# A change to a kernel

A Trainium2 kernel in raw Bass. Each change is traced through the code before it is run; then its result is given, and at the end why.

## The inputs

From the reference program:

~~~python
D_MODEL = 1024
BATCH = 1
SEQ = 512
DEPTH = 2
GRID_W = 64
CTX_LEN = 256
N_MIXERS = 2
N_LAYERS_A = (DEPTH + N_MIXERS - 1) // N_MIXERS
N_LAYERS_B = DEPTH // N_MIXERS
N_MOD = 6
NORM_EPS = 1e-6
CHUNK = 128
GMLP_WIDTH = 2 * D_MODEL
GMLP_GROUP_CH = 128
GMLP_GROUPS = GMLP_WIDTH // GMLP_GROUP_CH
LN_EPS = 1e-5
RWKV_HEAD = 64
RWKV_HEADS = D_MODEL // RWKV_HEAD
DECAY_LORA = 64
AAA_LORA = 64
GATE_LORA = 160
GN_EPS = 64e-5
N_DIR = 2
N_GROUPS = 4
EXPERTS_PER_GROUP = 8
N_EXPERTS = N_GROUPS * EXPERTS_PER_GROUP
EXPERT_HIDDEN = 512
TOP_K = 2
MOE_BLOCK = 128
HEAD_DIM = 64
BLOCK = 128
A_HEADS = 8
A_KV_HEADS = 2
A_WINDOW = 128
B_HEADS = 8
B_CONFIGS = ((128, 1), (512, 4), (2048, 16))
NUM_BUCKETS = 32
MAX_DISTANCE = 2048
C_HEADS = 16
C_Q_RANK = 256
C_KV_RANK = 128
C_NOPE = 64
C_ROPE = 32
C_V = 64
ROPE_THETA = 10000.0
EPS = 1e-6
A_WIDTH = A_HEADS * HEAD_DIM
A_KV_WIDTH = A_KV_HEADS * HEAD_DIM
B_WIDTH = B_HEADS * HEAD_DIM
AB_WIDTH = A_WIDTH + B_WIDTH
def setup_inputs(seed=0):
    out = dict(first_inputs(seed))
    for name, value in second_inputs(seed + 1).items():
        if name != "x":
            out[name + "_2"] = value
    return out
def setup_inputs(seed=0):
    import zlib
    import numpy as np
    out = dict(_drawn_inputs(seed))
    spreads = {}
    factors = {'ga_b_in': 4.689,
     'ga_ln_g': 3.171,
     'ga_ln_b': 8.0,
     'ga_b_out': 4.057,
     'rw_w1': 6.46,
     'rw_w2': 7.443,
     'rw_a1': 2.755,
     'rw_k_k': 2.849,
     'rw_ln_g': 2.81,
     'rw_ln_b': 8.0,
     'moe_b_grp': 4.407,
     'moe_b_exp': 7.235,
     'norm_w_2': 8.0,
     'ab_sinks_2': 8.0,
     'c_q_norm_2': 8.0,
     'c_kv_norm_2': 8.0,
     'final_norm_2': 2.817}
    for name, (base, spread) in spreads.items():
        noise = np.random.default_rng([zlib.crc32(name.encode()), seed]).standard_normal(out[name].shape)
        drawn = base * np.exp(spread * noise) if base else spread * noise
        out[name] = jnp.asarray(drawn.astype(out[name].dtype))
    for name, factor in factors.items():
        out[name] = (out[name] * factor).astype(out[name].dtype)
    return out
~~~

## The kernel

This version passes the check below. Parts that the changes do not touch are left out, as marked.

~~~python
from contextlib import ExitStack, contextmanager
import numpy as np
import concourse.bass as bass
from concourse import mybir
P = 128
F32 = mybir.dt.float32
I32 = mybir.dt.int32
U32 = mybir.dt.uint32
ALU = mybir.AluOpType
ACT = mybir.ActivationFunctionType
AX = mybir.AxisListType.X
D = 1024
# ... lines 13 to 21 left out
NEG = -1.0e30
HALF = 512
# ... lines 24 to 56 left out
def side_by_side(parts):
    where, cols, at = {}, [], 0
    for k, v in parts.items():
        where[k] = (at, v.shape[1])
        at += v.shape[1]
        cols.append(np.asarray(v, np.float32))
    return where, np.ascontiguousarray(np.concatenate(cols, 1))
def constants():
    i, j = np.meshgrid(np.arange(P), np.arange(P), indexing="ij")
    return side_by_side({"ident": i == j, "before": i < j, "ones": np.ones((P, P)), "iota": np.tile(np.arange(P), (P, 1)),
# ... lines 67 to 84 left out
CHUNK = 64
# ... lines 86 to 90 left out
class Core:
    def __init__(self, nc, held, ins):
        self.nc, self.ins = nc, ins
        sb = lambda name, shape, dt=F32: held.enter_context(nc.sbuf_tensor(name, shape, dt))
        self.x = sb("x_tokens", [P, NTA, D])
        self.const = sb("const_cols", [P, CONST.shape[1]])
        self.ps = held.enter_context(nc.psum_tensor("banks", [P, 8, HALF], F32))
# ... lines 98 to 102 left out
    def c(self, name, parts=P):
        at, n = WHERE[name]
        return self.const[0:parts, at:at + n]
# ... lines 106 to 111 left out
def load_start(core, c_cols):
    nc, ins = core.nc, core.ins
    FIRST = 2
    with ExitStack() as held:
        sb = lambda name, shape, dt=F32: held.enter_context(nc.sbuf_tensor(name, shape, dt))
# ... lines 117 to 124 left out
        with nc.Block() as block:
# ... lines 126 to 148 left out
            def _(pe):
                pe.wait_ge(silu_done, 1)
                pe.wait_ge(const_in, 16)
                for k in range(KD):
                    last = pe.transpose(core.ps[:, 0, 2 * k:2 * k + 2], c_rows[:, k * P:(k + 1) * P], core.c("ident", 2)[:, 0:2])
# ... lines 154 to 177 left out
def norm_turn(core, tiles, gains, shifts, eps, hT, keep=None, loads=None, router=None):
# ... lines 179 to 185 left out
    with ExitStack() as held:
        sb = lambda name, shape, dt=F32: held.enter_context(nc.sbuf_tensor(f"{name}_{tag}", shape, dt))
# ... lines 188 to 198 left out
        with nc.Block() as block:
# ... lines 200 to 226 left out
                def evacuate(j):
                    dve.wait_ge(turned, 2 * j + 1)
                    dve.tensor_copy(hT[:, 0:4, tiles[j] * P:(tiles[j] + 1) * P],
                                    core.ps[:, 2 * (j % 2), :].rearrange("p (k c) -> p k c", k=4)).then_inc(moved_low, 1)
                for j, t in enumerate(tiles):
                    if j >= deep:
                        dve.wait_ge(turned, 2 * (j - deep + 1))
                        if keep is not None:
                            dve.wait_ge(kept[j % deep], 16 * (j // deep))
                    g, s = place[name(gains[j])], shifts[j]
                    dve.wait_ge(rooted, j + 1)
                    chain(dve.reciprocal(rs[:, j:j + 1], rs[:, j:j + 1]))
                    dve.wait_ge(spread_in[g], 16)
                    if s is not None:
                        dve.wait_ge(spread_in[place[name(s)]], 16)
                    op = dve.scalar_tensor_tensor(h[:, j % deep, :], core.x[:, t, :], rs[:, j:j + 1], spread[:, g, :], ALU.mult, ALU.mult)
                    if s is not None:
                        chain(op)
                        op = dve.tensor_tensor(h[:, j % deep, :], h[:, j % deep, :], spread[:, place[name(s)], :], ALU.add)
                    op.then_inc(h_ready, 1)
                    if j >= 1:
                        evacuate(j - 1)
                evacuate(n - 1)
            @block.tensor
            def _(pe):
                def logits(j):
                    wr, router_in = router
                    if j == 0:
                        pe.wait_ge(router_in, 64)
                    pe.wait_ge(moved_low, j + 1)
                    pe.wait_ge(moved_high, j + 1)
                    t = tiles[j]
                    for k in range(KD):
                        pe.matmul(core.ps[:, LOGITS, t * ROUTER:(t + 1) * ROUTER], hT[:, k, t * P:(t + 1) * P], wr[:, k, :], start=k == 0, stop=k == KD - 1)
                for j in range(n):
                    pe.wait_ge(h_ready, j + 1)
                    if j >= 2:
                        pe.wait_ge(moved_low, j - 1)
                        pe.wait_ge(moved_high, j - 1)
                    for half in range(2):
                        for k in range(4):
                            c0 = (half * 4 + k) * P
                            last = pe.transpose(core.ps[:, 2 * (j % 2) + half, k * P:(k + 1) * P], h[:, j % deep, c0:c0 + P], core.c("ident"))
                        last.then_inc(turned, 1)
                    if router is not None and j:
# ... lines 272 to 277 stand in the diff
    nc, ins = core.nc, core.ins
    w_in = ins["ga_w_in"][0].rearrange("(k p) n -> p k n", p=P)
    w_out = ins["ga_w_out"][0].rearrange("(k p) n -> p k n", p=P)
    N = 2 * W // HALF
    NU = N // 2
    TOK = TA // 2
    GB = KW // 4
    with ExitStack() as held:
        sb = lambda name, shape, dt=F32: held.enter_context(nc.sbuf_tensor(name, shape, dt))
        uT = sb("u_channels", [P, KW, TA])
        v = sb("v_tokens", [P, NTA, W])
        wring = sb("gmlp_weights", [P, 2, KD, HALF])
        b_u = sb("b_u_cols", [P, KW])
        zeros = sb("zero_rows", [P, HALF // 2])
        b_v = sb("b_v_spread", [P, W])
        ln_g = sb("ln_g_spread", [P, W])
        ln_b = b_v
        ws = sb("spatial", [P, KW, P])
        wsT = ws
        bs = sb("spatial_bias", [P, HALF])
        stats = sb("v_stats", [P, NTA, W // HALF, 6])
        mv = sb("v_mean_var", [P, NTA, 2])
        eps = sb("ln_eps", [P, NTA])
        REST = [(0, m) for m in range(2, NMOD)] + [(1, m) for m in range(NMOD)]
        WS_BANKS = (6, 7, 0, 1)
        SLOTS, UNIT, BEGIN = 4, 2, 2
        UNITS = KD // UNIT * len(REST)
        spare = uT[:, :, :].rearrange("p k t -> p (k t)")
        ada = spare[:, 0:SLOTS * UNIT * D].rearrange("p (s k n) -> p s k n", s=SLOTS, k=UNIT)
        mod = spare[:, SLOTS * UNIT * D:SLOTS * UNIT * D + len(REST) * QW].rearrange("p (m c) -> p m c", c=QW)
        gain = spare[:, SLOTS * UNIT * D + len(REST) * QW:SLOTS * UNIT * D + (len(REST) + 3) * QW].rearrange("p (m c) -> p m c", c=QW)
        GAINS = [((0, 4), ins["norm2_g"], 0), ((1, 1), ins["norm1_g"], D), ((1, 4), ins["norm2_g"], D)]
        flat = hT[:, :, :].rearrange("p k t -> p (k t)")
        b_o, gt_l, gt_c = (flat[:, n * D:(n + 1) * D] for n in range(3))
        sems = held.enter_context(signals(nc, "consts_in ln_g_in ln_b_in cols_in w0_in w1_in v_sum v_biased v_done u_sum u_done ws_turned ws_ready dve_chain varied rooted zeros_set y_cleared mod_cleared mod_bias_in ada_in0 ada_in1 ada_in2 ada_in3 ada_used mod_added mod_scaled mod_stored", core.soft))
        consts_in, ln_g_in, ln_b_in, cols_in, w0_in, w1_in, v_sum, v_biased, v_done, u_sum, u_done, ws_turned, ws_ready, chain_s, varied, rooted, zeros_set, y_cleared, mod_cleared, mod_bias_in, ada_in0, ada_in1, ada_in2, ada_in3, ada_used, mod_added, mod_scaled, mod_stored = sems
        ada_in = [ada_in0, ada_in1, ada_in2, ada_in3]
        w_arrived = [w0_in, w1_in]
        ORDER = list(range(NU, N)) + list(range(NU))
        VS = NU * NTA
        def after_step(step):
            return range(max(0, 2 * (step - BEGIN)), min(UNITS, 2 * (step - BEGIN + 1)))
        with nc.Block() as block:
            @block.sync
            def _(sp):
# ... lines 323 to 356 left out
            def _(pool):
# ... lines 358 to 362 left out
                pool.dma_start(beyond, zeros[:, :].unsqueeze(1).to_broadcast([P, beyond.shape[1], HALF // 2])).then_inc(y_cleared, 16)
                pool.wait_ge(y_cleared, 16)
            @block.tensor
            def _(pe):
# ... lines 367 to 390 left out
                for g in range(KW):
                    pe.transpose(core.ps[:, WS_BANKS[g // 4], (g % 4) * P:(g % 4 + 1) * P], ws[:, g, :], core.c("ident")).then_inc(ws_turned, 1)
# ... lines 393 to 486 left out
        with nc.Block() as block:
# ... lines 488 to 500 left out
            def _(dve):
# ... lines 502 to 509 left out
                for half in range(2):
                    dve.wait_ge(out_sum, 2 * half + 2)
                    cols = slice(half * HALF, (half + 1) * HALF)
                    for t in range(NTA):
                        y = v[:, t, cols]
                        chain(dve.tensor_tensor(y, core.ps[:, (half * NTA + t) % 8, :], b_o[:, cols], ALU.add))
                        chain(dve.tensor_tensor(y, y, (gt_l if t < NT else gt_c)[:, cols], ALU.mult))
                        dve.tensor_tensor(core.x[:, t, cols], core.x[:, t, cols], y, ALU.add).then_inc(added, 1)
# ... lines 518 to 551 left out
def moe(core, layer, nt):
# ... lines 553 to 555 left out
    with ExitStack() as held:
        sb = lambda name, shape, dt=F32: held.enter_context(nc.sbuf_tensor(f"{name}_{layer}", shape, dt))
# ... lines 558 to 595 left out
def route(core, layer, nt, nb, br, weights, index, home, beyond, load_third):
# ... lines 597 to 599 left out
    with ExitStack() as held:
        sb = lambda name, shape, dt=F32: held.enter_context(nc.sbuf_tensor(f"{name}_{layer}", shape, dt))
# ... lines 602 to 608 left out
        both = sb("both", [P, nt + 1, E])
# ... lines 610 to 623 left out
        per = lambda ap, n: ap.unsqueeze(2).to_broadcast([P, nt, n])
        over = lambda ap, n: ap.unsqueeze(1).to_broadcast([P, nt, n])
        flat = lambda ap: ap.rearrange("p a t -> p (a t)")
        with nc.Block() as block:
# ... lines 628 to 631 left out
            def _(pe):
# ... lines 633 to 635 left out
                for u in range(nt):
                    last = pe.matmul(sums[:, u + 1:, :], core.c("ones"), both[:, u, :].unsqueeze(1).to_broadcast([P, nt - u, E]), start=False, stop=u == nt - 1)
# ... lines 638 to 649 left out
            def _(dve):
# ... lines 651 to 687 left out
                dve.tensor_tensor(over_cap[:, :, :], held_by.unsqueeze(2).to_broadcast([P, E, more]), caps[:, 0:more].unsqueeze(1).to_broadcast([P, E, more]), ALU.is_gt)
                do(dve.tensor_tensor(work[:, :, :, :], pos[:, 0:nt, :].unsqueeze(1).to_broadcast([P, 2, nt, E]), one_hot[:, :, :, :], ALU.mult))
# ... lines 690 to 692 left out
                dve.tensor_tensor(past[:, :, :], where.unsqueeze(2).to_broadcast([P, 2 * nt, more]), caps[:, 0:more].unsqueeze(1).to_broadcast([P, 2 * nt, more]), ALU.is_ge)
# ... lines 694 to 700 left out
                do(dve.tensor_tensor(work[:, :, :, :], one_hot[:, :, :, :], shift.unsqueeze(1).unsqueeze(1).to_broadcast([P, 2, nt, E]), ALU.mult))
                do(dve.tensor_reduce(moved, work[:, :, :, :].rearrange("p a t e -> p (a t) e"), AX, ALU.add))
                dve.tensor_tensor(lane_hot[:, :, :], iota[:, 0:CAP].unsqueeze(1).to_broadcast([P, 2 * nt, CAP]), row.unsqueeze(2).to_broadcast([P, 2 * nt, CAP]), ALU.is_equal)
# ... lines 704 to 709 left out
                dve.tensor_tensor(owner[:, :, :], whole.unsqueeze(1).to_broadcast([P, nbb + 1, E]), iota[:, 0:nbb + 1].unsqueeze(2).to_broadcast([P, nbb + 1, E]), ALU.is_le)
# ... lines 711 to 719 left out
def experts(core, layer, h_rows, y_rows, index, wgu, wd, gate_src, up_src, down_src, gu_in, down_in, beyond, xb, next_gu, next_d):
    nc = core.nc
    ps = core.ps
# ... lines 723 to 726 left out
    with ExitStack() as held:
        sb = lambda name, shape, dt=F32: held.enter_context(nc.sbuf_tensor(f"{name}_{layer}", shape, dt))
# ... lines 729 to 738 left out
        with nc.Block() as block:
# ... lines 740 to 769 left out
            def _(pe):
                def turn_x(e):
# ... lines 772 to 775 left out
                    for k in range(KD):
                        last = pe.transpose(ps[:, X_LOW + k // 4, (k % 4) * CAP:(k % 4 + 1) * CAP], xs[:, e % 2, k * P:(k + 1) * P], core.c("ident", CAP)[:, 0:CAP])
# ... lines 778 to 786 left out
                def turn_h(e, g):
# ... lines 788 to 790 left out
                    pe.transpose(ps[:, H, g * P:(g + 1) * P], h[:, g, :], core.c("ident")).then_inc(h_turned, 1)
# ... lines 792 to 877 left out
def experts_beyond(core, layer, nt, h_rows, y_rows, index, beyond, xb, next_gu, next_d, wgu, wd, gate_src, up_src, down_src):
    nc, ps = core.nc, core.ps
# ... lines 880 to 884 left out
    with ExitStack() as held:
        sb = lambda name, shape, dt=F32: held.enter_context(nc.sbuf_tensor(f"{name}_b{layer}", shape, dt))
# ... lines 887 to 893 left out
        def block_beyond(b):
            with signals(nc, "lanes_set x_in gu_here d_here x_turned x_moved gu_sum silu_done h_ready h_turned hT_ready y_sum y_ready y_stored", core.soft) as (
                    lanes_set, x_in, gu_here, d_here, x_turned, x_moved, gu_sum, silu_done, h_ready, h_turned, hT_ready, y_sum, y_ready, y_stored):
                with nc.Block() as block:
# ... lines 898 to 919 left out
                    def _(pe):
                        for k in range(KD):
                            last = pe.transpose(ps[:, X, k * ROWS:(k + 1) * ROWS], xb[:, k * P:(k + 1) * P], core.c("ident", ROWS)[:, 0:ROWS])
# ... lines 923 to 931 left out
                        pe.transpose(ps[:, H, 0:P], h[:, :], core.c("ident")).then_inc(h_turned, 1)
# ... lines 933 to 939 left out
                    def _(act):
# ... lines 941 to 943 left out
                        for j in range(QUARTERS):
                            act.dma_start(y_blocks[j][:, bass.ds(b, 1), :], ys[strip(j), :].unsqueeze(1)).then_inc(y_stored, 16)
# ... lines 946 to 959 left out
def combine(core, layer, nt, y_rows, weights, home, next_gu, next_d):
    nc = core.nc
    with ExitStack() as held:
        sb = lambda name, shape, dt=F32: held.enter_context(nc.sbuf_tensor(f"{name}_{layer}", shape, dt))
        y = sb("y_back", [P, 2, 2, D])
        gt = sb("gate_spread", [P, 2, D])
        s = held.enter_context(signals(nc, "gate_rows_in back_in0 back_in1 y_added dve_chain", core.soft))
        gate_rows_in, y_in0, y_in1, y_added, chain_s = s
        y_in = [y_in0, y_in1]
        with nc.Block() as block:
# ... lines 970 to 977 left out
            def _(pool):
                for t in range(nt):
                    if t >= 2:
                        pool.wait_ge(y_added, t - 1)
# ... lines 982 to 984 left out
            def _(dve):
                do = Chain(dve, chain_s)
                dve.wait_ge(gate_rows_in, 32)
                for t in range(nt):
# ... lines 989 to 993 left out
                    dve.tensor_tensor(core.x[:, t, :], core.x[:, t, :], y1, ALU.add).then_inc(y_added, 1)
DIRS = 2
# ... lines 996 to 1000 left out
LEVELS = 6
PARAMS = ("mu0", "mu1", "mu2", "mu3", "mu4", "mu5", "w0_0", "w0_1", "a0_0", "a0_1", "k_k", "k_a", "r_k", "one_less_k_a")
SQRT_E = float(np.exp(-0.5))
class Turns:
    def __init__(self, names):
        self.names, self.done = names, 0
    def of(self, name, rnd):
        return rnd * len(self.names) + self.names.index(name) + 1
# ... lines 1009 to 1017 left out
def run(steps):
    for _ in steps:
        pass
def rwkv(core, layer):
    nc, ins = core.nc, core.ins
    with ExitStack() as held:
        sb = lambda name, shape, dt=F32: held.enter_context(nc.sbuf_tensor(name, shape, dt))
        dram = lambda name, shape: nc.dram_tensor(name, shape, F32, kind="Internal").ap()
# ... lines 1026 to 1034 left out
        with ExitStack() as inputs:
            here = lambda name, shape: inputs.enter_context(nc.sbuf_tensor(name, shape, F32))
# ... lines 1037 to 1040 left out
            def loads(sp):
# ... lines 1042 to 1052 left out
                for z in range(DIRS):
# ... lines 1054 to 1061 left out
def projections(core, hT, wring, small, arrived, params, tw, ta, tg, tg2, r_dram, k_dram, v_dram, x_parked):
    nc, ins = core.nc, core.ins
    ps = core.ps
    HT2 = TA // 2
    with ExitStack() as held:
        sb = lambda name, shape, dt=F32: held.enter_context(nc.sbuf_tensor(name, shape, dt))
# ... lines 1068 to 1082 left out
        with nc.Block() as block:
# ... lines 1084 to 1161 left out
            def _(pe):
# ... lines 1163 to 1189 left out
                for k in range(KD):
                    pe.wait_ge(mix_ready, KD * 3 + k + 1)
                    for bank, cols in zip(LORA_BANKS[2], (slice(0, P), slice(P, GLORA))):
                        width = cols.stop - cols.start
                        last = pe.matmul(ps[0:width, bank, :], g1[:, k, cols], mix[:, 1, k, 0:T], start=k == 0, stop=k == KD - 1)
# ... lines 1195 to 1201 left out
    def wait(self, eng, name, n):
        eng.wait_ge(self.s[name], self.i * self.PER[name] + n)
    def wait_before(self, eng, name):
        if self.i:
            eng.wait_ge(self.s[name], self.i * self.PER[name])
class PrepareRoom:
    def __init__(self, core, held, c_, params, tw, ta, bonus, r_dram, k_dram, v_dram):
        self.core, self.c_, self.params, self.tw, self.ta, self.bonus = core, c_, params, tw, ta, bonus
        self.r_dram, self.k_dram, self.v_dram = r_dram, k_dram, v_dram
        sb = lambda name, shape: held.enter_context(core.nc.sbuf_tensor(name, shape, F32))
# ... lines 1212 to 1214 left out
        self.cum, self.e_neg = sb("decay_sum", [P, DIRS, TA]), sb("exp_minus_cum", [P, DIRS, TA])
        self.lg, self.a = sb("log_decay", [P, DIRS, TA]), sb("a_gate", [P, DIRS, TA])
        self.tot = sb("decay_whole", [P, DIRS, CHUNKS])
# ... lines 1218 to 1221 left out
class Prepare(Counted):
# ... lines 1223 to 1243 left out
    def on_tensor(self, pe):
        s, ps, H2 = self.s, self.m.core.ps, TA // 2
        self.wait(pe, "lora_in", 32)
        self.wait_before(pe, "bonus_kept")
        for n, (w, src) in enumerate(((self.m.w2, self.m.tw), (self.m.a2, self.m.ta))):
            for z in range(DIRS):
# ... lines 1250 to 1263 left out
        for half in range(2):
            if half:
                self.wait(pe, "kk_unit", 1)
            for t in range(NTA // 2):
                at = slice((half * (NTA // 2) + t) * P, (half * (NTA // 2) + t + 1) * P)
                last = pe.transpose(ps[:, 7, t * P:(t + 1) * P], self.m.kk2[:, at], self.m.core.c("ident"))
# ... lines 1270 to 1277 left out
    def on_scalar(self, act):
        s, ps, H2, pc = self.s, self.m.core.ps, TA // 2, self.m.pc
# ... lines 1280 to 1282 left out
        for n, (dst, at) in enumerate(((self.m.lg, 6), (self.m.a, 8))):
            for z in range(DIRS):
# ... lines 1285 to 1296 left out
        act.activation(self.m.kk, self.m.k, ACT.Copy, scale=col("k_k")).then_inc(s["kk_scaled"], 1)
# ... lines 1298 to 1302 left out
        act.activation(self.m.kk2.rearrange("p (t h c) -> p t h c", t=NTA, h=2), self.m.norm[:, :, :].unsqueeze(3).to_broadcast([P, NTA, 2, 64]),
# ... lines 1304 to 1307 left out
        for z in range(DIRS):
# ... lines 1309 to 1319 left out
    def on_vector(self, dve):
        s, ps, H2, b, pc = self.s, self.m.core.ps, TA // 2, self.to, self.m.pc
        r, kk, kk2, km = self.m.r, self.m.kk, self.m.kk2, [self.m.km0, self.m.km1]
        by_chunk = lambda ap: ap.rearrange("p (c t) -> p c t", t=CHUNK)
        spread = lambda ap: ap.unsqueeze(2).to_broadcast([P, CHUNKS, CHUNK])
# ... lines 1325 to 1332 left out
        for z in range(DIRS):
# ... lines 1334 to 1360 left out
        for z in range(DIRS):
# ... lines 1362 to 1384 left out
    def on_pool(self, pool):
# ... lines 1386 to 1388 left out
        for z in range(DIRS):
# ... lines 1390 to 1392 left out
        for z in range(DIRS):
# ... lines 1394 to 1398 left out
        for z in range(DIRS):
# ... lines 1400 to 1405 left out
        for z in range(DIRS):
# ... lines 1407 to 1409 left out
class Scan(Counted):
    PER = {"state_set": 1, "stepped": 11, "state": 22, "read": 8, "y_added": 16, "y_turned": 1, "y_moved": 1, "y_stored": 16}
    CTX, LAT = list(range(2 * NT, 2 * NTA)), list(range(2 * NT))
    ORDER = [CTX + LAT, CTX[::-1] + LAT[::-1]]
    NC = len(CTX)
    ROW = [slice(0, 64), slice(64, 128)]
    def __init__(self, core, c, sems, b, S, f_whole, y_tokens, y_dram, read_bank):
        self.core, self.b, self.S, self.f_whole, self.y_tokens, self.y_dram = core, b, S, f_whole, y_tokens, y_dram
        self.read_bank = read_bank
        self.use(sems, c)
    def store(self, sp):
        self.wait(sp, "y_moved", 1)
        sp.dma_start(self.y_dram.rearrange("(t p) d -> p t d", p=P)[:, :, self.i * P:(self.i + 1) * P], self.y_tokens[:, :, :]).then_inc(self.s["y_stored"], 16)
    def on_tensor(self, pe):
        s, ps, b, S, NC, row = self.s, self.core.ps, self.b, self.S, self.NC, self.ROW
        shared = self.read_bank == 3
        self.wait_before(pe, "y_moved")
        for j in range(CHUNKS):
            if j:
                self.wait(pe, "state", DIRS * min(j, CHUNKS - 1))
            else:
                self.wait(pe, "state_set", 1)
                pe.wait_ge(self.f_whole, 3 * self.i + 2)
            if j == NC:
                pe.wait_ge(self.f_whole, 3 * self.i + 3)
            if shared and j > NC:
                self.wait(pe, "y_added", DIRS * (j - NC))
            if j < CHUNKS - 1:
                for z in range(DIRS):
                    ch = self.ORDER[z][j]
                    for h in range(2):
                        last = pe.matmul(ps[row[h], 3, z * CHUNK:(z + 1) * CHUNK], b["F"][row[h], z, ch, :], S[row[h], z, j % 2, :], start=True, stop=True)
                last.then_inc(s["stepped"], 1)
            if j >= NC:
                if not shared and j > NC:
                    self.wait(pe, "y_added", DIRS * (j - NC))
                for z in range(DIRS):
                    ch = self.ORDER[z][j]
                    at = slice(HALF // 2 + z * CHUNK, HALF // 2 + (z + 1) * CHUNK)
                    for h in range(2):
                        last = pe.matmul(ps[row[h], self.read_bank, at], S[row[h], z, j % 2, :], b["Q"][row[h], z, ch * CHUNK:(ch + 1) * CHUNK], start=True, stop=True)
                last.then_inc(s["read"], 1)
            yield
        self.wait(pe, "y_added", DIRS * 2 * NT)
        for t in range(NT):
            last = pe.transpose(ps[:, 3, t * P:(t + 1) * P], b["Y"][:, t * P:(t + 1) * P], self.core.c("ident"))
        last.then_inc(s["y_turned"], 1)
        yield
    def on_vector(self, dve):
        s, ps, b, S, NC = self.s, self.core.ps, self.b, self.S, self.NC
        shared = self.read_bank == 3
        dve.memset(S[:, :, :, :], 0.0).then_inc(s["state_set"], 1)
        for j in range(CHUNKS):
            if shared and j >= NC:
                self.wait(dve, "read", j - NC + 1)
            if j < CHUNKS - 1:
                self.wait(dve, "stepped", j + 1)
                for z in range(DIRS):
                    ch = self.ORDER[z][j]
                    dve.scalar_tensor_tensor(S[:, z, (j + 1) % 2, :], ps[:, 3, z * CHUNK:(z + 1) * CHUNK], b["E"][:, z, ch:ch + 1], b["G"][:, z, ch, :],
                                             ALU.mult, ALU.add).then_inc(s["state"], 1)
            if j >= NC:
                self.wait(dve, "read", j - NC + 1)
                if j > NC:
                    self.wait(dve, "y_added", DIRS * (j - NC))
                for z in range(DIRS):
                    ch = self.ORDER[z][j]
                    at = b["Y"][:, ch * CHUNK:(ch + 1) * CHUNK]
                    from_ = slice(HALF // 2 + z * CHUNK, HALF // 2 + (z + 1) * CHUNK)
                    dve.tensor_tensor(at, ps[:, self.read_bank, from_], at, ALU.add).then_inc(s["y_added"], 1)
            yield
    def on_scalar(self, act):
        self.wait(act, "y_turned", 1)
        self.wait_before(act, "y_stored")
        act.activation(self.y_tokens[:, :, :].rearrange("p t c -> p (t c)"), self.core.ps[:, 3, :], ACT.Copy).then_inc(self.s["y_moved"], 1)
def recurrence(core, params, tw, ta, bonus, r_dram, k_dram, v_dram, y_dram):
    nc, ins, ps = core.nc, core.ins, core.ps
    PAIRS = [(4, 5), (0, 1), (2, 3)]
    with ExitStack() as held:
        sb = lambda name, shape, dt=F32: held.enter_context(nc.sbuf_tensor(name, shape, dt))
        con = sb("scan_masks", [P, SCAN_CONST.shape[1]])
        sets = [{
            "AR": sb(f"a_and_r{q}", [P, DIRS, NTA, 2, P]),
            "B": sb(f"b_scaled{q}", [P, DIRS, TA]), "K": sb(f"k_scaled{q}", [P, DIRS, TA]),
            "V": sb(f"v_tokens_two_heads{q}", [P, NTA, P]),
            "E": sb(f"exp_whole{q}", [P, DIRS, CHUNKS]),
        } for q in range(2)]
        outs = [{
            "F": sb(f"state_factor{q}", [P, DIRS, CHUNKS, CHUNK]), "G": sb(f"state_addend{q}", [P, DIRS, CHUNKS, CHUNK]),
            "Q": sb(f"state_reader{q}", [P, DIRS, T]), "E": sb(f"exp_kept{q}", [P, DIRS, CHUNKS]),
            "Y": sb(f"y_channels{q}", [P, T]),
        } for q in range(2)]
        c_ = lambda name, n=1: con[:, SCAN_WHERE[name][0]:SCAN_WHERE[name][0] + n * SCAN_WHERE[name][1]]
        two = lambda name, shape: [sb(f"{name}{h}", shape) for h in range(2)]
        RB, MR = two("r_by_b", [P, 4, CHUNK]), two("m_and_rk", [P, 4, 2, CHUNK])
        L, LQ = two("l_rows", [P, 4, CHUNK]), two("l_quarters", [P, LEVELS - 1, 4, CHUNK])
# ... lines 1506 to 1509 left out
        state = sb("state", [P, DIRS, 2, CHUNK])
        y_tokens = sb("y_two_heads", [P, NT, P])
        lv = range(1, LEVELS)
        last_lv = LEVELS - 1
        beside = {1: ["RB"], 2: ["TA"], 3: ["TB", "TK"], 4: ["MV"], 5: []}
        PE = Turns(["XA", "XM", "P2"] + [x for n in lv for x in [f"Z{n}_0", f"Z{n}_1", f"XX{n}_0", f"XX{n}_1"] + beside[n]]
                   + ["WU", "Q", "G", "YC", "F"])
        DVE = Turns(["XA_0", "XA_1", "XM_0", "XM_1", "MR_0", "MR_1"] + [x for n in lv for x in [f"XX{n}_0", f"XX{n}_1"] + (["RB"] if n == 1 else [])]
                    + ["WU_1", "QG"])
        ACTS = Turns(["L_0", "L_1"] + [x for n in lv for x in [f"Z{n}_0", f"Z{n}_1"] + (beside[n] if n > 1 else [])] + ["WU_0", "YC", "F"])
        POOL = Turns([f"LQ{n}_{h}" for n in lv for h in range(2)])
        named = held.enter_context(signals(nc, " ".join(["products by_dve by_act by_pool f_whole const_in"] + list(Scan.PER) + list(Prepare.PER))))
        products, by_dve, by_act, by_pool, f_whole, const_in = named[:6]
# ... lines 1523 to 1526 left out
        scan = [Scan(core, c, scan_s, outs[c % 2], state, f_whole, y_tokens, y_dram, 3 if c < KD - 1 else 7) for c in range(KD)]
        nothing = iter(())
        units = [(z, ti) for z in range(DIRS) for ti in range(2)]
# ... lines 1530 to 1533 left out
        by_dir = lambda ap: ap.rearrange("p (z t) c -> p z t c", z=DIRS)
        both = lambda name, n, w: c_(name, n).rearrange("p (z c) -> p z c", z=DIRS)[:, :, 0:w].unsqueeze(2).to_broadcast([P, DIRS, 2, w])
        upto = c_("lt0", 4).rearrange("p (z a c) -> p z a c", z=DIRS, a=2)[:, :, 1, :].unsqueeze(2).to_broadcast([P, DIRS, 2, CHUNK])
        fours = lambda ap, w=CHUNK: ap.rearrange("p (u c) -> p u c", c=w)
        low, high = slice(0, 4 * CHUNK), slice(4 * CHUNK, 8 * CHUNK)
        rounds = [(c, rnd, pair) for c in range(KD) for rnd, pair in enumerate(PAIRS)]
        with nc.Block() as block:
            @block.sync
            def _(sp):
                sp.dma_start(con[:, :], ins["scan_const"]).then_inc(const_in, 16)
                prepare[0].load(sp, products, 0)
                for c in range(KD):
                    if c + 1 < KD:
                        prepare[c + 1].load(sp, products, PE.of("F", 3 * (c - 1) + 2) if c else 0)
                    if c:
                        scan[c - 1].store(sp)
                scan[KD - 1].store(sp)
                scan[KD - 1].wait(sp, "y_stored", 16)
            @block.tensor
            def _(pe):
                pe.wait_ge(const_in, 16)
                run(prepare[0].on_tensor(pe))
                late = nothing
                for R, (c, rnd, pair) in enumerate(rounds):
                    b = sets[c % 2]
                    if rnd == 0:
                        ahead = prepare[c + 1].on_tensor(pe) if c + 1 < KD else nothing
                        behind = scan[c - 1].on_tensor(pe) if c else nothing
                    lat = pair[0] < NT
                    tok = lambda ti: slice(pair[ti] * P, (pair[ti] + 1) * P)
                    ch = lambda ti, cc: 2 * pair[ti] + cc
                    part = lambda ti, cc: slice(ch(ti, cc) * CHUNK, (ch(ti, cc) + 1) * CHUNK)
                    wait = lambda sem, order, name, back=0: pe.wait_ge(sem, order.of(name, R - back)) if R >= back else None
                    ar = 2 if lat else 1
                    wide = ar * CHUNK
                    if rnd == 0:
                        prepare[c].wait(pe, "set_ready", 1)
                    wait(by_act, ACTS, "YC", 1)
                    for u, (z, ti) in enumerate(units):
                        for h, cc in quads:
                            last = pe.matmul(ps[to_row(h, cc), 4 * h + 1, u * CHUNK:(u + 1) * CHUNK], b["AR"][row[h], z, pair[ti], 0, inner[cc]],
                                             b["B"][row[h], z, part(ti, cc)], start=True, stop=True)
                    PE.mark(last, products, "XA")
                    wait(by_dve, DVE, "QG", 1)
                    for u, (z, ti) in enumerate(units):
                        for h, cc in quads:
                            last = pe.matmul(ps[from_row(h, cc), 4 * h, u * CHUNK:(u + 1) * CHUNK], b["B"][row[h], z, part(ti, cc)],
                                             b["AR"][row[h], z, pair[ti], 0, inner[cc]], start=True, stop=True)
                    PE.mark(last, products, "XM")
                    if rnd == 0:
                        prepare[c].wait(pe, "ar_ready", 2)
                    wait(by_act, ACTS, "F", 1)
                    for u, (z, ti) in enumerate(units):
                        for h, cc in quads:
# ... lines 1588 to 1593 stand in the diff
                            wait(by_dve, DVE, f"XA_{h}" if n == 1 else f"XX{n - 1}_{h}")
                            wait(by_pool, POOL, f"LQ{n}_{h}")
                            for u in range(4):
                                for cc in range(2):
                                    last = pe.matmul(ps[from_row(h, cc), 4 * h + 1, u * CHUNK:(u + 1) * CHUNK], LQ[h][to_row(h, cc), n - 1, u, :],
                                                     X[h][to_row(h, cc), 0, u, :], start=True, stop=True)
                            PE.mark(last, products, f"Z{n}_{h}")
                        if rnd == 0 and n == 1:
                            next(late, None)
                        if rnd == 0 and n < 5:
                            next(ahead, None)
                        for h in range(2):
                            if n == 1:
                                wait(by_dve, DVE, f"XM_{h}")
                            wait(by_act, ACTS, f"Z{n}_{h}")
                            for u in range(4):
                                for cc in range(2):
                                    here = from_row(h, cc)
                                    if n < last_lv:
                                        pe.matmul(ps[to_row(h, cc), 4 * h, u * CHUNK:(u + 1) * CHUNK], X[h][here, 1, u, :], Z[h][here, u, :], start=True, stop=True)
                                    last = pe.matmul(ps[here, 4 * h + 1, (4 + u) * CHUNK:(5 + u) * CHUNK], Z[h][here, u, :], X[h][here, 1, u, :], start=True, stop=True)
                            PE.mark(last, products, f"XX{n}_{h}")
                        if n == 1:
                            wait(by_dve, DVE, "MR_0")
                            wait(by_dve, DVE, "MR_1")
                            if lat:
                                for u, (z, ti) in enumerate(units):
                                    for h, cc in quads:
                                        last = pe.matmul(ps[row[cc], 4 * h + 2, u * CHUNK:(u + 1) * CHUNK], b["B"][row[h], z, part(ti, cc)],
                                                         b["AR"][row[h], z, pair[ti], 1, inner[cc]], start=True, stop=True)
                                PE.mark(last, products, "RB")
                            else:
                                PE.skip(pe, products, "RB")
                        if n == 2:
                            wait(by_dve, DVE, "RB")
                            for u, (z, ti) in enumerate(units):
                                last = pe.transpose(ps[:, 2, u * P:(u + 1) * P], b["AR"][:, z, pair[ti], 0, :], core.c("ident"))
                            PE.mark(last, products, "TA")
                        if n == 3:
                            for u, (z, ti) in enumerate(units):
                                last = pe.transpose(ps[:, 6, u * P:(u + 1) * P], b["B"][:, z, tok(ti)], core.c("ident"))
                            PE.mark(last, products, "TB")
                            wait(by_act, ACTS, "TA")
                            for u, (z, ti) in enumerate(units):
                                last = pe.transpose(ps[:, 2, u * P:(u + 1) * P], b["K"][:, z, tok(ti)], core.c("ident"))
                            PE.mark(last, products, "TK")
                        if n == 4:
                            if rnd == 0:
# ... lines 1642 to 1649 left out
                        if (rnd == 0 and n < 5) or (rnd == 1 and n in (2, 3)):
# ... lines 1651 to 1660 left out
                    if rnd == 0:
# ... lines 1662 to 1678 left out
                    if lat:
                        for ti in range(2):
                            at = slice(ti * CHUNK, (ti + 1) * CHUNK)
                            for z in range(DIRS):
# ... lines 1683 to 1694 left out
                    if rnd == 2:
                        late = ahead
                run(scan[KD - 1].on_tensor(pe))
            @block.vector
            def _(dve):
                dve.wait_ge(const_in, 16)
                for h in range(2):
                    dve.tensor_copy(XI[h][:, :, :, :].rearrange("p a u c -> p (a u) c"), c_("ident64").unsqueeze(1).to_broadcast([P, 8, CHUNK]))
                run(prepare[0].on_vector(dve))
                late = nothing
                for R, (c, rnd, pair) in enumerate(rounds):
                    b, out = sets[c % 2], outs[c % 2]
                    if rnd == 0:
                        ahead = prepare[c + 1].on_vector(dve) if c + 1 < KD else nothing
                        behind = scan[c - 1].on_vector(dve) if c else nothing
# ... lines 1710 to 1725 left out
                    if rnd == 0:
                        next(late, None)
                        next(ahead, None)
                    for n in lv:
# ... lines 1730 to 1747 left out
                        if (rnd == 0 and n > 2) or (rnd == 1 and n in (1, 3, 4)) or rnd == 2:
# ... lines 1749 to 1752 left out
                    for cc in range(2):
                        if lat:
                            for z in range(DIRS):
# ... lines 1756 to 1759 left out
                        last = dve.tensor_tensor(out["G"][:, :, at, :], by_dir(fours(ps[:, 4 * cc, high])),
                                                 b["E"][:, :, at].unsqueeze(3).to_broadcast([P, DIRS, 2, CHUNK]), ALU.mult)
                    DVE.mark(last, by_dve, "QG")
                    next(ahead, None)
                    if rnd == 2:
                        late = ahead
                run(scan[KD - 1].on_vector(dve))
            @block.scalar
            def _(act):
                copy = lambda dst, src: act.activation(dst, src, ACT.Copy)
                run(prepare[0].on_scalar(act))
                for R, (c, rnd, pair) in enumerate(rounds):
                    out = outs[c % 2]
                    if rnd == 0:
# ... lines 1774 to 1782 left out
                    for n in lv:
# ... lines 1784 to 1786 left out
                        if rnd == 0 and n < 5:
# ... lines 1788 to 1805 left out
                        if rnd == 0 or (rnd == 1 and n < 4) or (rnd == 2 and n < 5):
                            next(ahead, None)
                        if rnd == 2 and n == 5 and c:
                            scan[c - 1].on_scalar(act)
                    need("WU")
                    ACTS.mark(copy(WU[:, :, :, 0, :], ps[:, 1, :].rearrange("p (u a c) -> p u a c", u=4, a=2)), by_act, "WU_0")
                    if rnd < 2:
# ... lines 1813 to 1826 left out
                    if rnd < 2:
                        next(ahead, None)
                scan[KD - 1].on_scalar(act)
            @block.gpsimd
            def _(pool):
                pool.wait_ge(const_in, 16)
                run(prepare[0].on_pool(pool))
                quarters = lambda n: c_(f"q1_{n}", 2).rearrange("p (z c) -> p z c", z=DIRS).unsqueeze(2).to_broadcast([P, DIRS, 2, CHUNK])
                def whole_factor(R):
                    c, rnd, pair = rounds[R]
                    pool.wait_ge(by_act, ACTS.of("F", R))
                    at = outs[c % 2]["F"][:, :, 2 * pair[0]:2 * pair[1] + 2, :]
                    pool.tensor_tensor(at, at, c_("ident64").unsqueeze(1).unsqueeze(1).to_broadcast([P, DIRS, 4, CHUNK]), ALU.add).then_inc(f_whole, 1)
                for R, (c, rnd, pair) in enumerate(rounds):
                    if rnd == 0:
                        ahead = prepare[c + 1].on_pool(pool) if c + 1 < KD else nothing
                    for n in lv:
# ... lines 1844 to 1848 left out
                    for _ in range((1, 5, 3)[rnd]):
                        next(ahead, None)
                whole_factor(len(rounds) - 1)
def rwkv_out(core, layer, tg, tg2, bonus, v_dram, y_dram, x_parked):
    nc, ins, ps = core.nc, core.ins, core.ps
    HEADS = 2 * KD
    with ExitStack() as held:
        sb = lambda name, shape, dt=F32: held.enter_context(nc.sbuf_tensor(name, shape, dt))
# ... lines 1857 to 1868 left out
        per = lambda ap: ap.unsqueeze(2).to_broadcast([P, HEADS, 64])
        with nc.Block() as block:
# ... lines 1871 to 1886 left out
            def _(pe):
                def gate(t):
                    for half in range(2):
                        cols = slice(half * HALF, (half + 1) * HALF)
                        pe.matmul(ps[:, half, :], tg[:, t * P:(t + 1) * P], g2[:, cols], start=True, stop=False)
                        last = pe.matmul(ps[:, half, :], tg2[:, t * P:(t + 1) * P], g2b[:, cols], start=False, stop=True)
# ... lines 1893 to 1895 left out
                for t in range(NT):
                    pe.wait_ge(y_ready, t + 1)
                    for half in range(2):
                        for k in range(4):
                            c0 = (half * 4 + k) * P
                            last = pe.transpose(ps[:, 2 + half, k * P:(k + 1) * P], y[:, t % 2, c0:c0 + P], core.c("ident"))
# ... lines 1902 to 1928 left out
            def _(dve):
# ... lines 1930 to 1950 left out
                for t in range(NT):
# ... lines 1952 to 1960 left out
                    for half in range(2):
                        cols = slice(half * HALF, (half + 1) * HALF)
                        dve.wait_ge(out_sum, 2 * t + half + 1)
                        do(dve.tensor_tensor(V[:, cols], ps[:, 4 + 2 * (t % 2) + half, :], spread[:, 2, cols], ALU.mult))
                        dve.tensor_tensor(core.x[:, t, cols], core.x[:, t, cols], V[:, cols], ALU.add).then_inc(x_added, 1)
# ... lines 1966 to 1973 left out
def attention_constants():
# ... lines 1975 to 1983 left out
    times = np.where((dist >= 0) & (count > 0), np.log(np.maximum(count, 1)), NEG)
    buckets = np.stack([np.concatenate([one_hot, near[None]]), np.concatenate([one_hot, times[None]])], 1)
# ... lines 1986 to 1992 left out
def norm_in_place(core, gain, dst=None):
    nc = core.nc
    with ExitStack() as held:
        tag = "last" if dst is not None else "mid"
        sb = lambda name, shape, dt=F32: held.enter_context(nc.sbuf_tensor(f"{name}_{tag}", shape, dt))
# ... lines 1998 to 2030 left out
def attention(core, tag, units, w, w_out, w_in):
    nc, ps = core.nc, core.ps
    n = len(units)
    SLOTS, SUMS, TURNS, OUTS = 4, 4, 4, 6
    with ExitStack() as held:
        sb = lambda name, shape, dt=F32: held.enter_context(nc.sbuf_tensor(f"{name}_{tag}", shape, dt))
# ... lines 2037 to 2042 left out
        width = lambda i: units[i][1].shape[1]
        with nc.Block() as block:
# ... lines 2045 to 2048 left out
            def _(pe):
                for i in range(0, n + 4, 2):
# ... lines 2051 to 2059 left out
                    for j in (i - 2, i - 1):
                        if 0 <= j < n:
# ... lines 2062 to 2064 left out
                            for b in range(width(j) // P):
                                last = pe.transpose(ps[:, TURNS + j % 2, b * P:(b + 1) * P], s[:, j % SLOTS, b * P:(b + 1) * P], core.c("ident"))
# ... lines 2067 to 2113 left out
def gated_out(core, tag, o, z, w, w_in):
    nc, ps = core.nc, core.ps
    with ExitStack() as held:
        sb = lambda name, shape, dt=F32: held.enter_context(nc.sbuf_tensor(f"{name}_{tag}", shape, dt))
# ... lines 2118 to 2120 left out
        with nc.Block() as block:
            @block.tensor
            def _(pe):
                def turn(t):
                    pe.wait_ge(gated, t + 1)
                    for half in range(2):
                        for k in range(4):
                            c0 = (half * 4 + k) * P
                            last = pe.transpose(ps[:, half, k * P:(k + 1) * P], o[:, t, c0:c0 + P], core.c("ident"))
# ... lines 2130 to 2172 left out
def window_layer(core):
    nc, ins, ps = core.nc, core.ins, core.ps
    with ExitStack() as held:
        sb = lambda name, shape, dt=F32: held.enter_context(nc.sbuf_tensor(name, shape, dt))
# ... lines 2177 to 2201 left out
def window_inputs(core, hT, qT, kT, v, z, bias, sinks, e_dram):
    nc, ins, ps = core.nc, core.ins, core.ps
    with ExitStack() as held:
        sb = lambda name, shape, dt=F32: held.enter_context(nc.sbuf_tensor(name, shape, dt))
# ... lines 2206 to 2227 left out
        with nc.Block() as block:
# ... lines 2229 to 2243 left out
            def _(sp):
                for n, parts in enumerate(LOADS):
                    if n >= RING:
                        sp.wait_ge(product, last_of(n - RING))
                    for c0, cols, at in parts:
                        sp.dma_start(ring[:, n % RING, :, at:at + cols], w[:, :, c0:c0 + cols]).then_inc(w_in[n % RING], 16)
            @block.tensor
            def _(pe):
# ... lines 2252 to 2268 left out
                for i, (n, kind, at, cols, dst) in enumerate(SUMS):
# ... lines 2270 to 2272 left out
                    for k in range(KD):
                        if kind == "ch":
                            last = pe.matmul(ps[:, i % BANKS, :], ring[:, n % RING, k, at:at + cols], hT[:, k, :], start=k == 0, stop=k == KD - 1)
                        else:
                            last = pe.matmul(ps[:, i % BANKS, 0:cols], hT[:, k, kind * P:(kind + 1) * P], ring[:, n % RING, k, at:at + cols], start=k == 0, stop=k == KD - 1)
# ... lines 2278 to 2284 left out
            def _(act):
                for i, (n, kind, at, cols, dst) in enumerate(SUMS):
# ... lines 2287 to 2292 left out
                    else:
                        src = ps[:, i % BANKS, :] if kind == "ch" else ps[:, i % BANKS, 0:cols]
# ... lines 2295 to 2306 left out
def latent_layer(core):
    nc, ins, ps = core.nc, core.ins, core.ps
    with ExitStack() as held:
        sb = lambda name, shape, dt=F32: held.enter_context(nc.sbuf_tensor(name, shape, dt))
        qT, kT = sb("q_channels_c", [QK, C_HEADS, T]), sb("k_channels_c", [QK, C_HEADS, T])
        v, z = sb("v_tokens_c", [P, NT, D]), sb("z_tokens_c", [P, NT, D])
        con = sb("att_masks", [P, ATT_CONST.shape[1]])
# ... lines 2314 to 2331 left out
def latent_inputs(core, hT, qT, kT, v, z, con, w, wc, wc_in):
    nc, ins, ps = core.nc, core.ins, core.ps
    HF = ROPE // 2
    with ExitStack() as held:
        sb = lambda name, shape, dt=F32: held.enter_context(nc.sbuf_tensor(name, shape, dt))
# ... lines 2337 to 2355 left out
        ZP = [(0, 384, spare), (384, 384, wc), (768, 256, spare)]
        with nc.Block() as block:
# ... lines 2358 to 2362 left out
            def _(sp):
                def load_z(n):
                    c0, cols, wz = ZP[n]
                    sp.dma_start(wz[:, :, 0:cols], w[:, :, Z0 + c0:Z0 + c0 + cols]).then_inc(z_in, 16)
# ... lines 2367 to 2379 left out
            def _(pe):
# ... lines 2381 to 2386 left out
                for n, (c0, cols, wz) in enumerate(ZP):
                    pe.wait_ge(z_in, 16 * (n + 1))
                    for t in range(NT):
                        if step >= 4:
                            pe.wait_ge(z_done, step - 3)
                        for k in range(KD):
                            last = pe.matmul(ps[:, 4 + step % 4, 0:cols], hT[:, k, t * P:(t + 1) * P], wz[:, k, 0:cols], start=k == 0, stop=k == KD - 1)
# ... lines 2394 to 2397 left out
                for j in range(3):
                    for t in range(NT):
                        last = pe.transpose(ps[:, j, t * P:(t + 1) * P], first[:, t, j * P:(j + 1) * P], core.c("ident"))
# ... lines 2401 to 2404 left out
                for t in range(NT):
# ... lines 2406 to 2417 left out
                    for src, ready, turned, done in ((tq, q_ready, q_turned, qT_done), (tk, k_ready, k_turned, kT_done)):
# ... lines 2419 to 2422 left out
                        for g in range(4):
# ... lines 2424 to 2427 left out
                            for h in range(4):
                                last = pe.transpose(ps[0:QK, bank, h * P:(h + 1) * P], src[:, 4 * g + h, :], core.c("ident"))
                            last.then_inc(turned, 1)
            @block.scalar
            def _(act):
# ... lines 2433 to 2446 left out
                for n, (c0, cols, wz) in enumerate(ZP):
                    for t in range(NT):
                        step += 1
                        act.wait_ge(z_sum, step)
                        act.activation(z[:, t, c0:c0 + cols], ps[:, 4 + (step - 1) % 4, 0:cols], ACT.Silu).then_inc(z_done, 1)
# ... lines 2452 to 2462 left out
            def _(dve):
# ... lines 2464 to 2469 left out
                do(dve.tensor_tensor(A0, freq.unsqueeze(1).to_broadcast([P, NT, HF]), pos[:, :].unsqueeze(2).to_broadcast([P, NT, HF]), ALU.mult))
# ... lines 2471 to 2509 left out
                for t in range(NT):
                    tok = slice(t * P, (t + 1) * P)
                    per = lambda ap: ap.unsqueeze(1).to_broadcast([P, C_HEADS, HF])
# ... lines 2513 to 2530 left out
                    do(dve.tensor_copy(tk[:, :, HD:QK], kpe[:, t, :].unsqueeze(1).to_broadcast([P, C_HEADS, ROPE])))
# ... lines 2532 to 2537 left out
        core = Core(nc, held, ins)
# ... lines 2539 to 2554 left out
def kernel(**inputs):
# ... lines 2556 to 2564 left out
    for name, a in given.items():
        arrays[f"in_{name}_dram"] = a
        ins[name] = nc.dram_tensor(f"in_{name}_dram", a.shape, _mybir.dt.from_np(a.dtype), kind="ExternalInput").ap()
# ... lines 2568 to 2571 left out
~~~

## The check

Each version is built for the chip and then run in the instruction-level simulator with its race detector on. The run must end, and the outputs must be finite and agree with the reference within bounds. A version can fail by a data race, a semaphore race, a deadlock, NaN or inf, wrong values, a read of memory that it has not written, or a refusal by the build. The simulator fills memory that was never written with NaN and refuses most reads of bytes that still belong to an earlier tile.

## Change 1, to the kernel above

~~~diff
--- before.py
+++ after.py
@@ -272,6 +272,10 @@
                         logits(j - 1)
                 if router is not None:
                     logits(n - 1)
+def hold_clock(core, pe, into, times):
+    cols = into.shape[-1]
+    for _ in range(times):
+        pe.matmul(into.rearrange("p (a c) -> p a c", c=P), core.c("ident"), core.c("ident").unsqueeze(1).to_broadcast([P, cols // P, P]), start=True, stop=True)
 def mod_row(core, layer, stream, m):
     return (core.mods, ((layer * 2 + stream) * NMOD + m) * D)
 def gmlp(core, hT, c_cols):
@@ -1588,6 +1592,7 @@
                             last = pe.matmul(fours(ps[row[cc], 4 * h + 2, u * P:u * P + wide]), b["K"][row[h], z, part(ti, cc)],
                                              b["AR"][row[h], z, pair[ti], 0:ar, inner[cc]], start=True, stop=True)
                     PE.mark(last, products, "P2")
+                    hold_clock(core, pe, ps[:, 0, 4 * CHUNK:8 * CHUNK], 2)
                     for n in lv:
                         X = XI if n == 1 else XX
                         for h in range(2):
~~~

### Trace

1. Hunk one adds `hold_clock(core, pe, into, times)`: `times` matmuls with the identity as stationary and a broadcast identity as moving, both from `const_cols`, `start=True, stop=True`, no semaphore. Hunk two calls it in the recurrence's tensor stream, after `PE.mark(last, products, "P2")` and before `for n in lv`, on `ps[:, 0, 4 * CHUNK:8 * CHUNK]`, twice a round. With CHUNK = 64 that is bank 0, columns 256 to 511, all 128 partitions, in each of the 3·KD rounds.

2. Are the operands legal? `into` is [128, 256], so the rearrange gives [128, 2, 128]. The moving operand is [128, 128] unsqueezed and broadcast to [128, 2, 128], which streams 256 columns. The output is 256 fp32, 1 KiB, inside one 2 KiB bank. A broadcast moving operand already stands in `both[:, u, :].unsqueeze(1).to_broadcast(...)` in `route`. Partition counts agree at 128. Legality closes.

3. Are the read bytes written? `core.c("ident")` is the slice that the transposes of `load_start` read after `pe.wait_ge(const_in, 16)`. The same identity feeds "TA" and "TB". They are loaded long before the recurrence.

4. Does the write destroy live data in bank 0, columns 256 to 511? The printed reader is `by_dir(fours(ps[:, 4 * cc, high]))` with `high` = 256:512, so cc = 0 reads bank 0, marked "QG". In round R, `wait(by_dve, DVE, "QG", 1)` stands before XM, so round R-1's G has been read before the added matmuls of round R. Round R's G comes after the levels on the same queue, and PE matmuls complete in program order. The producing lines of G are among those left out. On the printed lines no value is lost.

5. Do the accumulate flags hurt? The Trainium skill's PSUM page says a first matmul clears has_written over the whole bank on the quadrants it writes. XM into bank 0 has `start=True, stop=True` per product, and is complete by then. The later XX products into bank `4 * h` also start and stop by themselves. No open group is visible in bank 0.

6. Who else touches bank 0 at that moment? XM writes `ps[from_row(h, cc), 4 * h, u * CHUNK:(u + 1) * CHUNK]`: for h = 0, bank 0, columns 0 to 255, over both row halves. `PE.mark(last, products, "XM")` releases its readers. The DVE turn list has "XM_0" and "XM_1", and XX1 does `wait(by_dve, DVE, f"XM_{h}")` before rewriting bank `4 * h`. So the vector engine reads bank 0 for XM_0 between those two points. The read instruction itself is left out, but the turn name and that wait fix its bank.

7. Is that DVE read ordered before the added matmuls? Round 0: the PE passes XA, XM, `prepare[c].wait(pe, "ar_ready", 2)`, then P2, which needs no earlier round; then the two added matmuls. None of these waits on XM_0 of round 0. A middle round, R = 4: the waits are YC of round 3, QG of round 3 and F of round 3; none names round 4. The last round has the same three. The first wait on XM_0 is inside n = 1, after Z1, hence after the added matmuls. In the other direction DVE waits at most for products that precede them; the added matmuls increment nothing. So the pair is unordered in every round.

8. Do different columns save it? The same PSUM page says a TensorE write and a VectorE read on one bank and quadrant collide even at disjoint columns, and asks for guarding by bank and quadrant. Here all four quadrants overlap. The surrounding code guards exactly this: in `Scan`, `shared = read_bank == 3` adds waits on "read" and "y_added" although the step uses columns 0:128 and the read uses 256 up. The suspicion stands: an unordered write in the bank that DVE is reading.

9. Could P2's length hide it? P2 has 16 matmuls, in which DVE may well finish XM_0, but DVE also has XA_0 and XA_1 first. That is timing, not order; a detector that goes by real overlap alone might see none.

10. Remaining places: no semaphore changes, so turn counts and waits stay balanced; no new wait means no new deadlock. Values and finiteness are not at risk on the printed lines. The one fault is the bank 0 conflict between `hold_clock` and the XM_0 read, present from round 0. The forecast is a data race, by PSUM bank conflict.

Verdict before the run: it fails with a data race (chance of passing: 14 in 100).

### Result

The version failed with a data race.

~~~text
PsumBankConflict: PSUM bank conflict (core 0): PE WRITE(banks) and the earlier Activation READ(banks) both use PSUM bank 0, partitions 0-31, and nothing orders them: the earlier instruction is Activation instruction #568 and engine PE is only synchronized with Activation instructions through #567.
Prior Instruction I-25998 : ACT Activation wait:S[products]>=2 out=[dt.float32@l_rows0_set+16384:[[256, 64], [1, 256]]] in=[dt.float32@banks_set:[[4096, 64], [1, 256]], 0, 1, 0] func=ActivationFunctionType.Copy 
Current Instruction I-11995 :  PE Matmult out=[dt.float32@banks_set+256:[[4096, 128], [1, 256]]] in=[dt.float32@const_cols_set:[[539, 128], [0, 2], [1, 128]], dt.float32@const_cols_set:[[539, 128], [1, 128]]] start_tensor_calc=True stop_tensor_calc=True tile_size=(128, 128) tile_position=(0, 0) 
~~~

## Trying a fix

Steps 6 to 8 found the unguarded bank 0, but named a DVE reader; the message names Activation instruction #568, with PE synchronized only through #567. It copies columns 0 to 255 of partitions 0 to 63 into `l_rows0` after `products>=2`, that is after XM, so it is likely turn "L_0". The added call writes columns 256 to 511 of that bank after P2, and PE first waits on XM's readers inside level 1. A repair that keeps the write in this bank must put it outside that reading interval. Directly before XM, `wait(by_dve, DVE, "QG", 1)` has already released bank 0 for XM itself, so no new wait is needed.

~~~diff
--- before.py
+++ after.py
@@ -1580,4 +1580,5 @@
                     PE.mark(last, products, "XA")
                     wait(by_dve, DVE, "QG", 1)
+                    hold_clock(core, pe, ps[:, 0, 4 * CHUNK:8 * CHUNK], 2)
                     for u, (z, ti) in enumerate(units):
                         for h, cc in quads:
@@ -1593,5 +1594,4 @@
                                              b["AR"][row[h], z, pair[ti], 0:ar, inner[cc]], start=True, stop=True)
                     PE.mark(last, products, "P2")
-                    hold_clock(core, pe, ps[:, 0, 4 * CHUNK:8 * CHUNK], 2)
                     for n in lv:
                         X = XI if n == 1 else XX
~~~

XM writes bank 0 on all four quadrants in the passing kernel, so every earlier reader of that bank is ordered before the new place, including round 0. XM's own readers wait for the products mark, which now follows the added matmuls on the same queue. No count or wait changes. The remaining risk is a check between full-array matmuls and XM's 64-row products in one bank; they share rows and issue in order, so a pass is likely. Chance of passing: 88 in 100.

The patched version passed the check.

The run bears out the cure: the filler now runs before XM's products mark and its readers. It adds no wait and gives up the filler's place between P2 and the levels. In round 0 no "QG" wait has "already released bank 0": the lambda skips it (`if R >= back else None`). "All four quadrants" rests on left-out `from_row`. On the printed lines level 1, after its `XM_0` and `Z1_0` waits, would also serve; that place was not run. The patched version was not run on a chip.

## Why change 1 failed

The rule, from the PSUM skill page and enforced by the checker, goes by bank and quadrant, not by address. Before the change, the next printed bank 0 write, XX1, followed `wait(by_act, ACTS, f"Z{n}_{h}")`, and Z1_0 comes after L_0 in `ACTS`. A chip would be harmed when the two overlap: the page measured PE writes against ScalarE reads raising PSUM_COLLISION, readers mostly getting wrong data.

The trace in hindsight. Steps 6 to 8 decided it: an unwaited write into a bank that XM's readers are still using. Step 10, "The one fault is the bank 0 conflict between `hold_clock` and the XM_0 read", is false: the reported reader is on the scalar engine, which step 6 passed over although `ACTS` begins with "L_0". The DVE read of XM_0 is likely a second such reader, but its line is left out; step 6's bank, step 7's "DVE waits at most for products that precede them" and step 8's "all four quadrants overlap" rest on it. The reported copy covers only two of the quadrants. The result settles step 9's doubt for the ScalarE reader: the check reports that nothing orders the pair, whatever the length of P2. Step 10's "Values and finiteness are not at risk" is too strong for a chip, where a colliding reader mostly gets wrong data. The second sentence of step 3 is false in a detail: `load_start` reads only `core.c("ident", 2)[:, 0:2]`, two rows and two columns of that slice. Its conclusion stands, since the transposes of `norm_turn` read the whole of `core.c("ident")`.

To carry over. When a matmul is added that writes a PSUM bank, list every ScalarE and VectorE turn that uses the bank in the quadrants it writes, and find the tensor-queue wait that covers each before the new write. Or place the write before the product that releases those turns, behind the waits for the bank's earlier readers. Disjoint columns do not help; a different bank or different quadrants do.
